# MLP down projection: a third crossed pair per group, block forms made in parts, and a new order of products and weight splits around it

A Trainium2 kernel in raw Bass, reviewed for correctness before it was run.

## The reference

~~~python
import math
import jax, jax.numpy as jnp
from jax import lax
import numpy as np
D_MODEL = 1024
BATCH = 1
SEQ = 512
DEPTH = 2
CHUNK = 64
N_META = 16
N_MIXERS = 2
D_FF = 4 * D_MODEL
EPS = 1e-6
M_HEADS = 8
M_DQK = D_MODEL // (2 * M_HEADS)
M_DV = D_MODEL // M_HEADS
M_QK = M_HEADS * M_DQK
M_V = M_HEADS * M_DV
M_IN = 2 * M_QK + 2 * M_V + 2 * M_HEADS
M_CHUNK = 64
A_HEADS = 8
A_DH = D_MODEL // (2 * A_HEADS)
A_DV = 2 * A_DH
Q_BLOCK = 128
SUBLN_EPS = 1e-5
N_MLSTM = (DEPTH + 1) // 2
N_DIFF = DEPTH // 2
kernel_name = "hybrid_mlstm_diffattn_stream_encoder"
def rmsnorm(x, g, eps=EPS):
    xf = x.astype(jnp.float32)
    y = xf * lax.rsqrt(jnp.mean(xf * xf, axis=-1, keepdims=True) + eps)
    return (y * g.astype(jnp.float32)).astype(x.dtype)
def chunk_end(p):
    if p < N_META:
        return N_META
    return N_META + ((p - N_META) // CHUNK + 1) * CHUNK
def mlstm_mixer(h, w_in, b_gate, head_gain, w_out):
    B, L, _ = h.shape
    f32 = jnp.float32
    proj = (h @ w_in).astype(f32)
    q, k, v, o, gates = jnp.split(proj, [M_QK, 2 * M_QK, 2 * M_QK + M_V, 2 * M_QK + 2 * M_V], axis=-1)
    gates = gates + b_gate.astype(f32)
    ig, fg = gates[..., :M_HEADS], gates[..., M_HEADS:]
    pad = (-L) % M_CHUNK
    Lp = L + pad
    nc = Lp // M_CHUNK
    def to_chunks(t, d):
        t = jnp.pad(t, ((0, 0), (0, pad), (0, 0)))
        return t.reshape(B, nc, M_CHUNK, M_HEADS, d).transpose(0, 3, 1, 2, 4)
    def gate_chunks(g):
        g = jnp.pad(g, ((0, 0), (0, pad), (0, 0)))
        return g.reshape(B, nc, M_CHUNK, M_HEADS).transpose(0, 3, 1, 2)
    qc = to_chunks(q, M_DQK) * (M_DQK ** -0.5)
    kc = to_chunks(k, M_DQK)
    vc = to_chunks(v, M_DV)
    igc = gate_chunks(ig)
    lfc = gate_chunks(jax.nn.log_sigmoid(fg))
    b = jnp.cumsum(lfc, axis=-1)
    b_end = b[..., -1]
    a = b_end[..., None] - b + igc
    def step(carry, inp):
        C, n, m = carry
        k_s, v_s, a_s, be = inp
        m_new = jnp.maximum(be + m, jnp.max(a_s, axis=-1))
        decay = jnp.exp(be + m - m_new)
        w = jnp.exp(a_s - m_new[..., None])
        C_new = decay[..., None, None] * C + jnp.einsum('bhs,bhsd,bhse->bhde', w, k_s, v_s)
        n_new = decay[..., None] * n + jnp.einsum('bhs,bhsd->bhd', w, k_s)
        return (C_new, n_new, m_new), (C, n, m)
    init = (jnp.zeros((B, M_HEADS, M_DQK, M_DV), f32),
            jnp.zeros((B, M_HEADS, M_DQK), f32),
            jnp.zeros((B, M_HEADS), f32))
    xs = (kc.transpose(2, 0, 1, 3, 4), vc.transpose(2, 0, 1, 3, 4),
          a.transpose(2, 0, 1, 3), b_end.transpose(2, 0, 1))
    _, (C_prev, n_prev, m_prev) = lax.scan(step, init, xs)
    C_prev = C_prev.transpose(1, 2, 0, 3, 4)
    n_prev = n_prev.transpose(1, 2, 0, 3)
    m_prev = m_prev.transpose(1, 2, 0)
    causal = np.tril(np.ones((M_CHUNK, M_CHUNK), dtype=bool))
    log_d = jnp.where(causal, b[..., :, None] - b[..., None, :] + igc[..., None, :], -jnp.inf)
    m_inter = b + m_prev[..., None]
    m_t = jnp.maximum(m_inter, jnp.max(log_d, axis=-1))
    d_mat = jnp.exp(log_d - m_t[..., None])
    s = jnp.einsum('bhctd,bhcsd->bhcts', qc, kc) * d_mat
    inter = jnp.exp(m_inter - m_t)
    num = (inter[..., None] * jnp.einsum('bhctd,bhcde->bhcte', qc, C_prev)
           + jnp.einsum('bhcts,bhcse->bhcte', s, vc))
    den = inter * jnp.einsum('bhctd,bhcd->bhct', qc, n_prev) + jnp.sum(s, axis=-1)
    hh = num / jnp.maximum(jnp.abs(den), jnp.exp(-m_t))[..., None]
    hh = hh.transpose(0, 2, 3, 1, 4).reshape(B, Lp, M_HEADS, M_DV)[:, :L]
    hh = hh * lax.rsqrt(jnp.mean(hh * hh, axis=-1, keepdims=True) + EPS)
    hh = hh * head_gain.astype(f32).reshape(M_HEADS, M_DV)
    out = (jax.nn.sigmoid(o) * hh.reshape(B, L, M_V)).astype(h.dtype)
    return out @ w_out
def diff_attention(h, w_in, lam_vecs, head_gain, w_out, layer_idx):
    B, L, _ = h.shape
    f32 = jnp.float32
    lambda_init = 0.8 - 0.6 * math.exp(-0.3 * layer_idx)
    proj = h @ w_in
    q, k, v = jnp.split(proj, 3, axis=-1)
    q = (q.astype(f32) * (A_DH ** -0.5)).reshape(B, L, A_HEADS, 2, A_DH)
    k = k.astype(f32).reshape(B, L, A_HEADS, 2, A_DH)
    v = v.astype(f32).reshape(B, L, A_HEADS, A_DV)
    lv = lam_vecs.astype(f32)
    lam = jnp.exp(jnp.sum(lv[0] * lv[1])) - jnp.exp(jnp.sum(lv[2] * lv[3])) + lambda_init
    pos = np.arange(L)
    cid = np.where(pos < N_META, 0, 1 + (pos - N_META) // CHUNK)
    outs = []
    for s0 in range(0, L, Q_BLOCK):
        e0 = min(s0 + Q_BLOCK, L)
        ke = min(L, chunk_end(e0 - 1))
        mask = cid[None, :ke] <= cid[s0:e0, None]
        sc = jnp.einsum('bqhcd,bkhcd->bhcqk', q[:, s0:e0], k[:, :ke])
        p = jax.nn.softmax(jnp.where(mask, sc, -jnp.inf), axis=-1)
        attn = p[:, :, 0] - lam * p[:, :, 1]
        outs.append(jnp.einsum('bhqk,bkhe->bqhe', attn, v[:, :ke]))
    o = jnp.concatenate(outs, axis=1)
    o = o * lax.rsqrt(jnp.mean(o * o, axis=-1, keepdims=True) + SUBLN_EPS)
    o = o * head_gain.astype(f32).reshape(A_HEADS, A_DV) * (1.0 - lambda_init)
    return o.reshape(B, L, A_HEADS * A_DV).astype(h.dtype) @ w_out
def sq_relu_mlp(y, w_up, w_down):
    u = y @ w_up
    return jnp.square(jax.nn.relu(u)) @ w_down
def setup_inputs(seed: int = 0) -> dict:
    key = jax.random.key(seed)
    ks = jax.random.split(key, 16)
    nrm = jax.random.normal
    f32 = jnp.float32
    x = nrm(ks[0], (BATCH, SEQ, D_MODEL), f32)
    meta_tokens = nrm(ks[1], (N_META, D_MODEL), f32)
    norm_gains = 1.0 + 0.02 * nrm(ks[2], (DEPTH, 2, D_MODEL), f32)
    mlstm_w_in = nrm(ks[3], (N_MLSTM, D_MODEL, M_IN), f32) * D_MODEL ** -0.5
    ig_bias = 0.1 * nrm(ks[4], (N_MLSTM, M_HEADS), f32)
    fg_bias = jnp.linspace(3.0, 6.0, M_HEADS, dtype=f32)[None, :] + 0.1 * nrm(ks[5], (N_MLSTM, M_HEADS), f32)
    mlstm_b_gate = jnp.concatenate([ig_bias, fg_bias], axis=-1)
    mlstm_head_gain = 1.0 + 0.02 * nrm(ks[6], (N_MLSTM, M_V), f32)
    mlstm_w_out = nrm(ks[7], (N_MLSTM, M_V, D_MODEL), f32) * M_V ** -0.5
    diff_w_in = nrm(ks[8], (N_DIFF, D_MODEL, 3 * D_MODEL), f32) * D_MODEL ** -0.5
    diff_lambda = 0.1 * nrm(ks[9], (N_DIFF, 4, A_DH), f32)
    diff_head_gain = 1.0 + 0.02 * nrm(ks[10], (N_DIFF, A_HEADS * A_DV), f32)
    diff_w_out = nrm(ks[11], (N_DIFF, A_HEADS * A_DV, D_MODEL), f32) * (A_HEADS * A_DV) ** -0.5
    mlp_w_up = nrm(ks[12], (DEPTH, D_MODEL, D_FF), f32) * D_MODEL ** -0.5
    mlp_w_down = nrm(ks[13], (DEPTH, D_FF, D_MODEL), f32) * D_FF ** -0.5
    final_gain = 1.0 + 0.02 * nrm(ks[14], (D_MODEL,), f32)
    return {"x": x, "meta_tokens": meta_tokens, "norm_gains": norm_gains,
            "mlstm_w_in": mlstm_w_in, "mlstm_b_gate": mlstm_b_gate,
            "mlstm_head_gain": mlstm_head_gain, "mlstm_w_out": mlstm_w_out,
            "diff_w_in": diff_w_in, "diff_lambda": diff_lambda,
            "diff_head_gain": diff_head_gain, "diff_w_out": diff_w_out,
            "mlp_w_up": mlp_w_up, "mlp_w_down": mlp_w_down, "final_gain": final_gain}
def reference(x, meta_tokens, norm_gains, mlstm_w_in, mlstm_b_gate, mlstm_head_gain, mlstm_w_out,
              diff_w_in, diff_lambda, diff_head_gain, diff_w_out, mlp_w_up, mlp_w_down, final_gain):
    B = x.shape[0]
    meta = jnp.broadcast_to(meta_tokens.astype(x.dtype)[None], (B, N_META, D_MODEL))
    h = jnp.concatenate([meta, x], axis=1)
    for i in range(DEPTH):
        j = i // N_MIXERS
        y = rmsnorm(h, norm_gains[i, 0])
        if i % N_MIXERS == 0:
            y = mlstm_mixer(y, mlstm_w_in[j], mlstm_b_gate[j], mlstm_head_gain[j], mlstm_w_out[j])
        else:
            y = diff_attention(y, diff_w_in[j], diff_lambda[j], diff_head_gain[j], diff_w_out[j], i)
        h = h + y
        h = h + sq_relu_mlp(rmsnorm(h, norm_gains[i, 1]), mlp_w_up[i], mlp_w_down[i])
    h = rmsnorm(h, final_gain)
    return h[:, N_META:]
_drawn_inputs = setup_inputs
def setup_inputs(seed=0):
    import zlib
    import numpy as np
    out = dict(_drawn_inputs(seed))
    spreads = {}
    factors = {'mlstm_head_gain': 5.08, 'diff_lambda': 8.0, 'diff_head_gain': 7.245, 'final_gain': 2.853}
    for name, (base, spread) in spreads.items():
        noise = np.random.default_rng([zlib.crc32(name.encode()), seed]).standard_normal(out[name].shape)
        drawn = base * np.exp(spread * noise) if base else spread * noise
        out[name] = __import__('jax').numpy.asarray(drawn.astype(out[name].dtype))
    for name, factor in factors.items():
        out[name] = (out[name] * factor).astype(out[name].dtype)
    return out
~~~

## The kernel before

This version passed the check below.

Parts that the change does not touch are left out, as marked.

~~~python
from contextlib import ExitStack
import math
import concourse.bass as bass
from concourse import mybir
ALU = mybir.AluOpType
ACT = mybir.ActivationFunctionType
AX = mybir.AxisListType
F32 = mybir.dt.float32
F32R = mybir.dt.float32r
BF16 = mybir.dt.bfloat16
ds = bass.ds
P = 128
D = 1024
NMETA = 16
X = 512
T = NMETA + X
HALF = T // 2
CB = D // P
FF = 4096
GROUPS = FF // D
HEADS = 8
DQK = 64
GATE_COL = 3072
FG_ROW = 32
EPS = 1e-6
SUBLN_EPS = 1e-5
LAMBDA_INIT = 0.8 - 0.6 * math.exp(-0.3)
NEG = -1e30
SCORE_SCALE = DQK ** -0.5
NM_MAX = 28.0
RING = 4
RAW = 2
AHEAD = 2
CAME = [(0, 0, 0), (9, 9, 8)]
U_IN0, U_OUT0 = 0, 24
U_IN1, U_OUT1 = 32, 56
U_END = 64
PLAIN = 2
DOWN_FROM = 6
PAIRS = 8 * GROUPS
def is_up(i):
    return 0 <= i < PAIRS and i % 8 < 4
def crossed(i):
    return is_up(i) and i >= PLAIN or crossed_down(i)
def crossed_down(i):
    return 0 <= i < PAIRS - 8 and i % 8 >= DOWN_FROM
def sent_down(i):
    return 0 <= i < PAIRS - 8 and i % 8 >= 4
def pe_order():
    for i in range(PAIRS):
        if not crossed(i):
            yield from [(i, 0), (i, 1)]
            continue
        if not crossed(i - 1):
            yield from [(i, "A11"), (i, "A12"), (i, "S1"), (i, "S2")]
        else:
            yield from [(i, "S2"), (i, "A12")]
        if crossed(i + 1):
            yield from [(i, "S4"), (i, "S3"), (i + 1, "A11"), (i + 1, "S1"), (i, "A22")]
        else:
            yield from [(i, "S3"), (i, "S4"), (i, "A22")]
def counted(things):
    return {x: n + 1 for n, x in enumerate(things)}
DONE = counted(pe_order())
READY = counted((i, e) for i in range(PAIRS) for e in (("A1", "S14", "S23", "A22") if crossed(i) else (0, 1)))
TAKEN = counted((i, m) for i in range(PAIRS) if not sent_down(i) for m in range(2))
SENT_OUT = counted((i, m) for i in range(PAIRS) if sent_down(i) for m in range(2))
RANK = counted(i for i in range(PAIRS) if crossed(i))
COPIED = counted((i, e) for i in range(PAIRS) if crossed(i) for e in ("P1", "P5", "U2"))
ADDED = counted((i, e) for i in range(PAIRS) if crossed(i) for e in ("C22", "C1"))
SENT = counted(i for i in range(PAIRS) if sent_down(i))
STEP = (counted(("gain_t", "meta_t0", "gate_mm", "u_t", "m_spread")) | counted(("hm_rd", "ym_hi", "ucol_rd"))
        | counted(("gain_rd", "ym_made", "gwh_done", "gw_ready", "ym_lo")))
FACTOR = 6
N_DONE, N_READY, N_TAKEN, N_OUT, N_CROSSED, N_COPIED, N_ADDED, N_SENT = (
    len(x) for x in (DONE, READY, TAKEN, SENT_OUT, RANK, COPIED, ADDED, SENT))
SLOT = {"A11": 0, "A12": 1, "S2": 2, "S3": 3, "S1": 4, "S4": 5, "A22": 6}
FORM = {"S1": 0, "S2": 1, "S3": 2, "A22": 3}
BLOCK_FORM = {"S2": 0, "S1": 1, "A22": 2, "S3": 3}
BLOCK_ORDER = ("S1", "S2", "S3", "A22")
BLOCK_MADE = {"S3": 1, "S1": 2, "S2": 3, "A22": 4}
BANK = {"A12": 0, "S1": 1, "S4": 1, "A11": 2, "S2": 2, "S3": 2, "A22": 2}
C22_BANK = 3
LAST_BANKS = [0, 2, 3, 1, 0, 1, 0, 1]
def bank_set(i):
    return 4 * (i % 2)
ALL = [(0, HALF), (HALF, HALF)]
SEQ = [(NMETA, X)]
B_SUM = 6
B_S0, B_ND = 2, 6
QSPLIT = 256
PIECES = [(0, 0, 256, B_S0, 0), (1, 128, 256, B_S0, 256),
# ... lines 93 to 95 left out
DCOL = [sum(q[2] - q[1] for q in PIECES[:n]) for n in range(len(PIECES) + 1)]
DW = DCOL[-1]
D_FULL = DCOL[-2]
P_BANKS = [(B_S0, 384, 0), (B_S0 + 1, 416, 384), (B_S0 + 2, 272, 800), (B_S0 + 3, 272, 1072)]
P_CUTS = [(D_FULL, DW), (0, 800), (800, D_FULL)]
DIAG = [(DCOL[0], 128), (DCOL[1], 128), (DCOL[5], 128), (DCOL[3], 128), (DCOL[6], 16)]
B_SC, B_TR1, B_PV1 = (2, 4), 6, 7
B_V1 = B_SC[1] + 1
X_BANKS = [4, 5, 2, 3]
OUT_BANKS = [(4, 5), (6, 7), (2, 3), (4, 5)]
TAIL = 4
XH = X // 2
# ... lines 108 to 113 left out
def tail_tokens(part):
    return slice(NMETA + XH * part, NMETA + XH * (part + 1))
B_Q1 = 3
TILES0 = [(0, 128), (128, 128), (256, 128), (384, 128), (512, 16)]
TILES1 = [(16, 128), (144, 128), (272, 128), (400, 128), (0, 16)]
def wait(eng, sem, value):
    if not isinstance(value, int) or value > 0:
        eng.wait_ge(sem, value)
def heads_loop(eng, lead, step, tail=1):
# ... lines 123 to 130 left out
def exists(h):
    return not isinstance(h, int) or 0 <= h < HEADS
def program(nc, a, out):
    with ExitStack() as ctx:
# ... lines 135 to 148 left out
        h = new("h", [P, CB, T])
        blocks_f, blocks_r = (place(n, [P, 4, 4, HALF], dt, [h_at], limit) for n, dt in (("blocks_f", F32), ("blocks_r", F32R)))
        y_at = cursor[0]
        yh = new("yh", [P, CB, T], F32R)
# ... lines 153 to 258 left out
        ps = ctx.enter_context(nc.psum_tensor("ps", [P, 8, 512], F32))
        h_sum = nc.dram_tensor("h_sum", [CB, P, T], F32).ap()
        gate_rows = nc.dram_tensor("gate_rows", [2 * HEADS, T], F32).ap()
        def sem(name):
            return ctx.enter_context(nc.semaphore(name))
# ... lines 264 to 274 left out
        h_ready, yh_done, y_ready, sq_done, acc_done, sum_done, ln_done, rb_ready = sems(
            "h_ready yh_done y_ready sq_done acc_done sum_done ln_done rb_ready")
        sqa_done, ah_done, a_ready = sems("sqa_done ah_done a_ready")
        m_raw = [sem(f"m_raw{i}") for i in range(RAW)]
        m_hi, m_lo, s_made, m_done, c_done, m_evac, m_out = sems("m_hi m_lo s_made m_done c_done m_evac m_out")
# ... lines 280 to 379 left out
        def _(sp):
# ... lines 381 to 420 left out
            def mlp(layer):
                up = a["mlp_w_up"][layer]
                down = a["mlp_w_down"][layer].rearrange("(g k p) m -> g p k m", k=CB, p=P)
                for i in range(PAIRS):
# ... lines 425 to 427 left out
                    else:
                        sp.wait_ge(m_lo, layer * N_READY + READY[i - 2, "A22" if crossed(i - 2) else 1])
                    src = columns(up, g * D + 256 * j, 256) if is_up(i) else down[g, :, :, 256 * j:256 * j + 256]
                    sp.dma_start(raw[:, i % 2, :, :], src).then_inc(m_raw[i % 2], 16)
# ... lines 432 to 453 left out
        def _(pool):
# ... lines 455 to 508 left out
            def residuals(layer):
# ... lines 510 to 515 left out
                for i in range(PAIRS):
                    for m in range(2):
# ... lines 518 to 520 left out
                        pool.dma_start(h_sum[2 * (i % 8) - 8 + m, :, t0:T], ab[m][:, t0:T], accum_op=ALU.add).then_inc(h_sent[m], 16)
                pool.wait_ge(m_done, N_DONE * layer + DONE[PAIRS - 9, "A22"])
                for m in range(2):
                    pool.wait_ge(h_sent[m], 16 * N_SENT * (layer + 1))
                for q in range(4):
                    if q > 0:
                        pool.wait_ge(m_done, N_DONE * layer + DONE[PAIRS - 9 + q, "A22"])
                    pool.dma_start(h[:, 2 * q:2 * q + 2, t0:T], h_sum[2 * q:2 * q + 2, :, t0:T].rearrange("k p t -> p k t")).then_inc(h_back, 16)
            residuals(0)
            pool.wait_ge(m_done, DONE[PAIRS - 5, "A22"])
            nc.gpsimd.memset(qmask[0:64, :], NEG)
            nc.gpsimd.memset(kmask[0:64, :], 1.0).then_inc(mask_base, 1)
# ... lines 533 to 560 left out
        def _(act):
# ... lines 562 to 620 left out
            norm_factor(0, ALL, 4)
            fg = slice(FG_ROW, FG_ROW + HEADS)
            act.wait_ge(gate_dve, 1)
            nc.scalar.activation(gabs[fg, :], gx[fg, :], ACT.Abs, bias=bias_f[fg, 0:1]).then_inc(gate_act, 1)
# ... lines 625 to 760 left out
            def mlp(layer, spans):
# ... lines 762 to 765 left out
                def form_hi(i, group):
                    act.wait_ge(s_made, 4 * (ranks + RANK[i] - 1) + (3 if group == "S23" else 4))
                    act.wait_ge(m_done, items + last_use(i, "S3" if group == "S23" else "S4"))
                    rows = slice(8, 16) if group == "S23" else slice(16, 24)
                    copy(hi[1 - i % 2][:, rows, :], lof[1 - i % 2][:, rows, :]).then_inc(m_hi, 1)
                def natural_hi(i, both):
                    act.wait_ge(m_raw[i % 2], 16 * (PAIRS // 2 * layer + i // 2 + 1))
                    act.wait_ge(m_done, items + last_use(i, "A12" if both else "A22"))
                    if both:
                        copy(hi[1 - i % 2][:, 0:8, :], raw[:, i % 2, :, 0:P]).then_inc(m_hi, 1)
                    else:
                        copy(hi[1 - i % 2][:, 24:28, :], raw[:, i % 2, second_k(i), P:2 * P]).then_inc(m_hi, 1)
                def snap(i, what):
                    act.wait_ge(m_done, items + DONE[i, {"P1": "A11", "P5": "S1", "U2": "S2"}[what]])
                    if what == "P1":
                        if crossed(i - 1):
                            act.wait_ge(c_done, adds + ADDED[i - 1, "C1"])
                        elif i > PLAIN:
                            act.wait_ge(c_done, adds + ADDED[max(k for k in range(i) if crossed(k)), "C1"])
                        copy(pu[:, 0, 0:w], product_bank(layer, i, "A11")).then_inc(p_copied, 1)
                    elif what == "P5":
                        copy(p5[i % 2][:, 0:w], product_bank(layer, i, "S1")).then_inc(p_copied, 1)
                    else:
                        copy(pu[:, 1, 0:w], product_bank(layer, i, "S2")).then_inc(p_copied, 1)
                def positive(i, m):
                    if not crossed(i):
                        act.wait_ge(m_done, items + DONE[i, m])
                    else:
                        if m == 1:
                            act.wait_ge(m_done, items + DONE[i, "A22"])
                        act.wait_ge(c_done, adds + ADDED[i, "C22" if m else "C1"])
                    wait(act, ah_done, 8 * (4 * layer + i // 8) + 2 * (i % 8) + m - 1)
                    nc.scalar.activation(pair_tokens(tb[m], layer, i), pair_out(layer, i, m), ACT.Relu).then_inc(m_evac, 1)
                def squares(i, m):
# ... lines 800 to 804 left out
                    if i >= PAIRS - 8:
                        act.wait_ge(a_ready, b - 1)
                    if i == 0:
                        act.wait_ge(h_saved, 64 * (layer + 1))
                    elif i % 8 == 0:
                        act.wait_ge(m_done, items + DONE[i - 1, "A22"])
                    if i == PAIRS - 8:
                        act.wait_ge(h_sent[m], 16 * N_SENT * (layer + 1))
                    nc.scalar.activation(square_out(layer, i, m), halves(tb[m][:, t0:T]), ACT.Square).then_inc(sqa_done, 1)
                    nc.scalar.activation(ah[:, k, t0:T], tb[m][:, t0:T], ACT.Square).then_inc(ah_done, 1)
                def last_down(i, m):
                    k = 2 * (i % 8) + m - 8
                    act.wait_ge(h_ready, base_h(2 * layer + 2) + k + 1)
                    if layer == 0:
                        norm_prep(2, k, ALL)
                    else:
                        wait(act, acc_done, 32 + k)
                        nc.scalar.activation(abuf[:, NMETA:T], h[:, k, NMETA:T], ACT.Square).then_inc(sq_done, 1)
                        copy(hg[:, k, :], h[:, k, NMETA:T], gains[:, 48 + k:49 + k]).then_inc(hg_done, 1)
                def send(i, m):
                    if not crossed(i):
                        act.wait_ge(m_done, items + DONE[i, m])
                    elif m == 0:
                        act.wait_ge(c_done, adds + ADDED[i, "C1"])
                    else:
                        act.wait_ge(m_done, items + DONE[i, "A22"])
                        act.wait_ge(c_done, adds + ADDED[i, "C22"])
                    wait(act, h_sent[m], sent_before(layer, i))
                    copy(pair_tokens(ab[m], layer, i), pair_out(layer, i, m)).then_inc(m_out, 1)
                def block_hi(i, name):
                    act.wait_ge(b_made, 4 * ((GROUPS - 1) * layer + i // 8) + BLOCK_MADE[name])
                    if name in ("S3", "A22"):
                        act.wait_ge(m_done, items + DONE[i - i % 8 + DOWN_FROM - 1, 1])
                    copy(block_form(layer, name), blocks_f[:, :, BLOCK_FORM[name], 0:w]).then_inc(b_hi, 1)
                def finish(i, m):
                    if sent_down(i):
                        send(i, m)
                    elif is_up(i):
                        squares(i, m)
                    elif i >= PAIRS - 4:
                        last_down(i, m)
                def forms_hi(n):
                    act.wait_ge(t_made, 16 * layer + 16)
                    copy(th[:, n, :, 0:w], tf[:, n, :, 0:w]).then_inc(th_done, 1)
                for i in range(PAIRS):
                    if i == 0:
                        plain_hi(layer, 1, 0)
                        plain_hi(layer, 1, 1)
                        norm_factor(norm, spans)
                        for n in range(4):
                            forms_hi(n)
                    begins = crossed(i) and not crossed(i - 1)
                    if i == 1:
                        positive(0, 1)
                    if sent_down(i - 1):
                        send(i - 1, 1)
                    if sent_down(i) and i % 8 == 4:
                        squares(i - 1, 1)
                    if begins:
                        snap(i, "P1")
                        if i == PLAIN:
                            squares(0, 0)
                            squares(0, 1)
                        if not is_up(i):
                            block_hi(i, "S3")
                        snap(i, "P5")
                        if i == PLAIN:
                            squares(1, 0)
                    first_down = begins and not is_up(i)
                    if crossed(i + 1) and first_down and DOWN_FROM > 5:
                        form_hi(i + 1, "S14")
                    if crossed(i) and (begins or not is_up(i)):
                        snap(i, "U2")
                    if i == PLAIN:
                        squares(1, 1)
                    if first_down:
                        block_hi(i, "A22")
                    if crossed(i + 1) and not (first_down and DOWN_FROM > 5):
                        form_hi(i + 1, "S14")
                    if crossed(i) and is_up(i) and not begins:
                        snap(i, "U2")
                    if crossed(i + 1):
                        form_hi(i + 1, "S23")
                    if i > 1 and not in_tail(layer, i - 1) and not sent_down(i - 1) and not (sent_down(i) and i % 8 == 4) and not begins:
                        finish(i - 1, 1)
                    if crossed(i + 1):
                        natural_hi(i + 1, False)
                    elif 1 <= i < PAIRS - 1:
                        plain_hi(layer, i + 1, 1)
                    if sent_down(i) and i % 8 == DOWN_FROM - 1:
                        block_hi(i, "S1")
                        block_hi(i, "S2")
                    if not crossed(i) and not in_tail(layer, i):
                        if layer == 0 and i == PAIRS - 1:
# ... lines 899 to 904 left out
                    if i + 2 < PAIRS:
                        if crossed(i + 2):
                            natural_hi(i + 2, True)
                        else:
                            plain_hi(layer, i + 2, 0)
# ... lines 910 to 953 left out
            def step1(hd, par, pair):
# ... lines 955 to 1024 left out
                if exists(hd - 1):
                    act.wait_ge(ssq_done1, hd)
                    parts = (slice(0, X),) if exists(hd) else (slice(0, XH), slice(XH, X))
                    at = lambda c: slice(NMETA + c.start, NMETA + c.stop)
                    for c in parts:
                        nc.scalar.activation(acc[:, at(c)], ps[:, B_PV1, c], ACT.Ln, bias=eps_s[:, 0:1]).then_inc(hln_done1, 1)
# ... lines 1031 to 1035 left out
                if exists(hd - 1) and not exists(hd):
                    for n in range(2):
                        cols = slice(XH * n, XH * (n + 1))
                        act.wait_ge(z_mul1, HEADS + n)
                        copy(ah[:, HEADS - 1, NMETA + XH * n:NMETA + XH * (n + 1)], zf[:, cols]).then_inc(zh_rd1, 1)
# ... lines 1041 to 1070 left out
        def _(dve):
            V = nc.vector
# ... lines 1073 to 1087 left out
            def scaled(u, k, spans, dest, src=None):
                dve.wait_ge(unit_done, u + 1)
                V.tensor_tensor(tokens(dest, spans), src or banks(k, spans), tokens(rb[:, :], spans), ALU.mult).then_inc(evac, 1)
            dve.wait_ge(first_pe, STEP["gain_t"])
            V.tensor_copy(gains[:, 0:32], ps[:, 6, 0:32]).then_inc(first_dve, 1)
# ... lines 1093 to 1268 left out
            def residual(u, k, b, spans, ready=None, src=None):
                dve.wait_ge(unit_done, u + 1)
                ins = V.tensor_tensor(tokens(h[:, b, :], spans), src or banks(k, spans), tokens(h[:, b, :], spans), ALU.add)
                ins.then_inc(evac, 1)
                if ready is not None:
# ... lines 1274 to 1288 left out
            def y_forms(layer, norm, k):
                t0, w = mlp_shape(layer)
                kb, gain, made = k % 4, gains[:, 8 * norm + k:8 * norm + k + 1], 16 * layer
                first, second = h[:, k, t0:t0 + w], h[:, k, t0 + w:T]
                if k < 4:
# ... lines 1294 to 1296 left out
                else:
                    dve.wait_ge(t_made, made + kb + 1)
                    for f, x, other in ((1, second, tf[:, 0, kb, 0:w]), (2, second, thf[:, 3, kb, 0:w]), (3, first, tf[:, 1, kb, 0:w])):
                        if f == 3:
                            dve.wait_ge(t_made, made + 4 + 3 * kb + 1)
                        V.scalar_tensor_tensor(tf[:, f, kb, 0:w], x, gain, other, ALU.mult, ALU.subtract).then_inc(t_made, 1)
            def mlp(layer, spans):
# ... lines 1304 to 1307 left out
                def form(i, name, after):
                    made = 4 * (ranks + RANK[i] - 1)
                    r, f = raw[:, i % 2, :, :], lof[1 - i % 2]
                    k1, k2 = first_k(i), second_k(i)
                    a11, a12, a21, a22 = r[:, k1, 0:P], r[:, k2, 0:P], r[:, k1, P:2 * P], r[:, k2, P:2 * P]
                    out_rows = slice(4 * SLOT[name], 4 * SLOT[name] + 4)
                    x, y, op = {"S1": (a21, a22, ALU.add), "S3": (a11, a21, ALU.subtract),
                                "S2": (f[:, 16:20, :], a11, ALU.subtract), "S4": (a12, f[:, 8:12, :], ALU.subtract)}[name]
                    if name == "S1":
                        dve.wait_ge(m_raw[i % 2], 16 * (PAIRS // 2 * layer + i // 2 + 1))
                    wait(dve, s_made, after and made + after)
                    dve.wait_ge(m_done, items + last_use(i, name))
                    V.tensor_tensor(f[:, out_rows, :], x, y, op).then_inc(s_made, 1)
                def form_lo(i, group):
                    dve.wait_ge(s_made, 4 * (ranks + RANK[i]))
                    dve.wait_ge(m_hi, layer * N_READY + READY[i, group])
                    rows = slice(8, 16) if group == "S23" else slice(16, 24)
                    V.tensor_tensor(lo[1 - i % 2][:, rows, :], lof[1 - i % 2][:, rows, :],
                                    hi[1 - i % 2][:, rows, :].bitcast(F32), ALU.subtract).then_inc(m_lo, 1)
                def natural_lo(i, both):
                    dve.wait_ge(m_hi, layer * N_READY + READY[i, "A1" if both else "A22"])
                    rows, src = (slice(0, 8), raw[:, i % 2, :, 0:P]) if both else (slice(24, 28), raw[:, i % 2, second_k(i), P:2 * P])
                    V.tensor_tensor(lo[1 - i % 2][:, rows, :], src, hi[1 - i % 2][:, rows, :].bitcast(F32),
                                    ALU.subtract).then_inc(m_lo, 1)
                def block_of(i, m):
                    return 8 * (4 * layer + i // 8) + 2 * (i % 8) + m
                def total(i, name):
                    if name == "C1":
                        dve.wait_ge(m_done, items + DONE[i, "S4"])
                        dve.wait_ge(p_copied, copies + COPIED[i, "U2"])
                        o = x = first_row(layer, i)
                        y = pu[:, :, 0:w]
                    else:
                        dve.wait_ge(m_done, items + DONE[i, "S3"])
                        dve.wait_ge(p_copied, copies + COPIED[i, "P5"])
                        dve.wait_ge(*freed(layer, i - 2, 1))
                        o, x, y = c22_bank(layer, i), product_bank(layer, i, "S3"), p5[i % 2][:, 0:w]
                    V.tensor_tensor(o, x, y, ALU.add).then_inc(c_done, 1)
                def act_lo(i, m):
                    b, k = block_of(i, m), 2 * (i % 8) + m
                    dve.wait_ge(ah_done, b + 1)
                    V.tensor_tensor(halves(al[:, k, t0:T]), square_out(layer, i, m), halves(ah[:, k, t0:T]).bitcast(F32),
                                    ALU.subtract).then_inc(a_ready, 1)
                def block_forms(i, names):
                    made = 4 * ((GROUPS - 1) * layer + i // 8)
                    b11, b12, b21, b22 = (blocks_f[:, :, n, 0:w] for n in range(4))
                    for name in names:
                        if name == "S3":
                            dve.wait_ge(sqa_done, block_of(i - 1, 1) + 1)
                            dve.wait_ge(a_ready, block_of(i - 1, 1) + 1)
                        else:
                            dve.wait_ge(b_made, made + BLOCK_MADE[name] - 1)
                        o, x, y, op = {"S3": (b22, b22, b12, ALU.subtract), "S1": (b12, b12, b11, ALU.subtract),
                                       "S2": (b11, b22, b11, ALU.add), "A22": (b21, b21, b11, ALU.subtract)}[name]
                        V.tensor_tensor(o, x, y, op).then_inc(b_made, 1)
                def block_lo(i, name):
                    n = BLOCK_FORM[name]
                    dve.wait_ge(b_made, 4 * ((GROUPS - 1) * layer + i // 8) + (3 if name in ("S1", "S3") else 4))
                    dve.wait_ge(b_hi, form_count(layer, i, name))
                    V.tensor_tensor(blocks_r[:, :, n, 0:w], blocks_f[:, :, n, 0:w], block_form(layer, name).bitcast(F32),
                                    ALU.subtract).then_inc(b_lo, 1)
                def scale_residual():
                    dve.wait_ge(ms_rd, layer + 1)
                    for q in range(4):
                        rows = h[:, 2 * q:2 * q + 2, t_in:T]
                        V.tensor_tensor(rows, rows, ab[1][:, t_in:T].unsqueeze(1).broadcast_to([P, 2, T - t_in]),
                                        ALU.mult).then_inc(h_scaled, 1)
                def refine_factor():
                    made, ms, r = FACTOR * layer + 5, ab[1][:, t_in:T], rb[:, t_in:T]
                    dve.wait_ge(rb_ready, norm + 1)
                    V.scalar_tensor_tensor(ms, ms, -1.0, r, ALU.mult, ALU.mult).then_inc(h_scaled, 1)
                    dve.wait_ge(h_scaled, made)
                    V.scalar_tensor_tensor(r, ms, 2.0, r, ALU.add, ALU.mult).then_inc(h_scaled, 1)
                    dve.wait_ge(h_scaled, made + 1)
                def evacuate(i, m):
                    k = 2 * (i % 8) + m - 8
                    dve.wait_ge(h_back, 64 * (layer + 1))
                    dve.wait_ge(m_done, items + DONE[i, m])
                    V.tensor_tensor(tokens(tbuf, spans), pair_out(layer, i, m), tokens(h[:, k, :], spans), ALU.add).then_inc(row_sum, 1)
                    dve.wait_ge(row_sum, 8 * layer + k + 1)
                    V.tensor_tensor(h[:, k, t_in:T], tbuf[:, t_in:T], rb[:, t_in:T], ALU.mult).then_inc(m_evac, 1)
                    if i >= PAIRS - 4:
# ... lines 1390 to 1393 left out
                        else:
                            dve.wait_ge(sq_done, 32 + k + 1)
                            if k == 0:
                                V.tensor_copy(acc[:, NMETA:T], abuf[:, NMETA:T]).then_inc(acc_done, 1)
                            else:
                                dve.wait_ge(acc_done, 32 + k)
                                V.tensor_tensor(acc[:, NMETA:T], acc[:, NMETA:T], abuf[:, NMETA:T], ALU.add).then_inc(acc_done, 1)
                def forms_lo(n):
                    dve.wait_ge(th_done, 4 * layer + n + 1)
                    dve.wait_ge(t_made, 16 * layer + 16)
                    V.tensor_tensor(tl[:, n, :, 0:w], tf[:, n, :, 0:w], th[:, n, :, 0:w].bitcast(F32), ALU.subtract).then_inc(tl_done, 1)
                for i in range(PAIRS):
                    if i == 0:
                        plain_lo(layer, 1, 0)
                        plain_lo(layer, 1, 1)
                        for n in range(4):
                            forms_lo(n)
                    begins = crossed(i) and not crossed(i - 1)
                    up_before = crossed(i - 1) and is_up(i - 1)
                    if i > 0 and not is_up(i - 1) and not in_tail(layer, i - 1) and not sent_down(i - 1):
                        evacuate(i - 1, 1)
                    if sent_down(i) and i % 8 == 4:
                        act_lo(i - 1, 0)
                        act_lo(i - 1, 1)
                        block_forms(i, ("S3", "S1", "S2"))
                    if begins and not is_up(i):
                        block_lo(i, "S3")
                    if crossed(i + 1):
                        form_lo(i + 1, "S14")
                    if begins and not is_up(i):
                        total(i, "C22")
                        block_lo(i, "A22")
                    if up_before and not sent_down(i):
                        act_lo(i - 1, 0)
                    if sent_down(i) and i % 8 == 4 and DOWN_FROM > 5:
                        block_forms(i, ("A22",))
                    if sent_down(i) and i % 8 == DOWN_FROM - 1:
                        block_lo(i, "S1")
                        if DOWN_FROM == 5:
                            block_forms(i, ("A22",))
                        block_lo(i, "S2")
                    if crossed(i + 1):
                        form_lo(i + 1, "S23")
                    if crossed(i) and not (begins and not is_up(i)):
                        total(i, "C22")
                    if crossed(i) and crossed(i + 1):
                        total(i, "C1")
                    if i == PLAIN:
                        for n in range(4):
                            act_lo(n // 2, n % 2)
                    elif i > 1 and is_up(i - 1) and not sent_down(i):
                        act_lo(i - 1, 1)
                    if crossed(i) and not crossed(i + 1):
                        total(i, "C1")
                    if crossed(i + 1):
                        natural_lo(i + 1, False)
                    elif 1 <= i < PAIRS - 1:
                        plain_lo(layer, i + 1, 1)
                    if layer == 0 and i == PAIRS - 1:
                        split(U_IN1, 0)
                    if i == PLAIN:
                        refine_factor()
                    elif not is_up(i) and not in_tail(layer, i) and not sent_down(i):
                        evacuate(i, 0)
                    if crossed(i + 2):
                        natural_lo(i + 2, True)
                        form(i + 2, "S1", 0)
                        form(i + 2, "S3", 0)
                        form(i + 2, "S2", 1)
                        form(i + 2, "S4", 3)
                        if i == 0:
                            scale_residual()
                    elif i + 2 < PAIRS:
                        plain_lo(layer, i + 2, 0)
                    elif layer == 0 and i == PAIRS - 1:
                        split(U_IN1 + 1, 1)
                if layer == 0:
                    evacuate(PAIRS - 1, 1)
            out_product(0, U_OUT0, 1, ALL)
            dve.wait_ge(lamv_in, 16)
            V.tensor_tensor(lamv[:, 0, :], lamv[:, 0, :], lamv[:, 1, :], ALU.mult)
            V.tensor_tensor(lamv[:, 2, :], lamv[:, 2, :], lamv[:, 3, :], ALU.mult).then_inc(lam_dve, 1)
            dve.wait_ge(lam_dve, 1)
            V.tensor_reduce(lam[:, 0:2], lamv[:, :, :].rearrange("p (a b) d -> p a b d", b=2)[:, :, 0, :], AX.X, ALU.add).then_inc(lam_dve, 1)
            dve.wait_ge(lam_act, 1)
            V.scalar_tensor_tensor(lam[:, 4:5], lam[:, 3:4], -LAMBDA_INIT, lam[:, 2:3], ALU.add, ALU.subtract).then_inc(lam_dve, 1)
            V.tensor_scalar(gains[:, 40:48], gains[:, 40:48], 1.0 - LAMBDA_INIT, None, ALU.mult).then_inc(lam_dve, 1)
            dve.wait_ge(lam_dve, 4)
            mlp(0, ALL)
            split(U_IN1 + 2, 2)
# ... lines 1484 to 1487 left out
            def maxima(n, i):
                for c in range(2):
                    dve.wait_ge(sc_done[c], n + 1)
                    w = NMETA + P * (i + 1)
                    if i < 3:
                        V.tensor_reduce(stat[:, i % 2, c:c + 1], ps[:, B_SC[c], 0:w], AX.X, ALU.max,
                                        negate=True).then_inc(max_done[c], 1)
                    else:
                        V.tensor_reduce(stat[:, i % 2, c:c + 1], ps[:, B_SC[c]:B_SC[c] + 2, 0:HALF], AX.XY, ALU.max,
                                        negate=True).then_inc(max_done[c], 1)
            def weights(hd, n, i):
                w = NMETA + P * (i + 1)
# ... lines 1500 to 1536 left out
            def step1(hd, par, pair):
# ... lines 1538 to 1594 left out
                if exists(hd - 1):
                    for n, c in enumerate((slice(0, X),) if exists(hd) else (slice(0, XH), slice(XH, X))):
                        dve.wait_ge(rs_rd1, hd + n)
                        V.tensor_tensor(zf[:, c], zf[:, c], acc[:, NMETA + c.start:NMETA + c.stop], ALU.mult).then_inc(z_mul1, 1)
# ... lines 1599 to 1607 left out
                if exists(hd - 1) and not exists(hd):
                    for n in range(2):
                        cols = slice(NMETA + XH * n, NMETA + XH * (n + 1))
                        dve.wait_ge(zh_rd1, HEADS + n)
                        last = V.tensor_tensor(al[:, HEADS - 1, cols], zf[:, XH * n:XH * (n + 1)],
# ... lines 1613 to 1630 left out
            def tail_out(part):
                dve.wait_ge(frs, part + 1)
                for i in (2 * part, 2 * part + 1):
                    dve.wait_ge(out_t[1], i + 1)
                    for q in range(2):
                        cols = slice(XH * q, XH * (q + 1))
                        V.tensor_scalar(fin[:, i, X + XH * q:X + XH * (q + 1)], ps[:, OUT_BANKS[i][1], cols], lam[:, i:i + 1], None,
                                        ALU.mult).then_inc(fmul_dve, 1)
# ... lines 1639 to 1645 left out
        def _(pe):
# ... lines 1647 to 1665 left out
            def mean_squares(n, spans, bank=B_SUM):
                pe.wait_ge(acc_done, 8 * n + 8)
                for s, (t0, w) in enumerate(spans):
                    last = mm(ps[:, bank + s, 0:w], ones, acc[:, t0:t0 + w], start=True, stop=True)
                last.then_inc(sum_done, 1)
            def y_block(n):
# ... lines 1672 to 1833 left out
            def mlp(layer, spans):
# ... lines 1835 to 1839 left out
                def plain(i, m, first, end):
# ... lines 1841 to 1844 left out
                    for kb in range(first, end):
                        if (i, m) == (0, 0):
                            pe.wait_ge(y_ready, 8 * norm + kb + 1)
                        if not is_up(i) and i % 8 == 4 and m == 0:
                            pe.wait_ge(a_ready, 8 * (4 * layer + i // 8) + kb + 1)
                        for n, (x, y) in enumerate(((hi, mh), (hi, ml), (lo, mh))):
                            for s, (c0, cw) in enumerate(spans):
# ... lines 1852 to 1863 left out
                def product(i, name):
# ... lines 1865 to 1872 left out
                    if name in ("A11", "S1", "A12"):
                        pe.wait_ge(*freed(layer, i - 2, int(name == "A11")))
                    elif name == "A22":
                        pe.wait_ge(c_done, adds + ADDED[i, "C22"])
                    else:
                        pe.wait_ge(p_copied, copies + COPIED[i, {"S2": "P1", "S4": "P5", "S3": "U2"}[name]])
                    row = 4 * SLOT[name]
                    for kb in range(4):
# ... lines 1881 to 2117 left out
_INS = ["x", "meta_tokens", "norm_gains", "mlstm_w_in", "mlstm_b_gate", "mlstm_head_gain", "mlstm_w_out",
        "diff_w_in", "diff_lambda", "diff_head_gain", "diff_w_out", "mlp_w_up", "mlp_w_down", "final_gain"]
_OUTS = [((1, X, D), "float32")]
def kernel(**inputs):
# ... lines 2122 to 2127 left out
    for name in _INS:
        arr = _np.ascontiguousarray(inputs[name])
        arrays[f"in_{name}_dram"] = arr
        args[name] = nc.dram_tensor(f"in_{name}_dram", arr.shape, _mybir.dt.from_np(arr.dtype), kind="ExternalInput").ap()
    shape, dtype = _OUTS[0]
    out = nc.dram_tensor("out_0_dram", shape, _mybir.dt.from_np(_np.dtype(dtype)), kind="ExternalOutput").ap()
# ... lines 2134 to 2137 left out
~~~

## The change

The change widens the seven-product scheme in the down projection from two pairs per group to three by setting `DOWN_FROM` to 5, so that only pair 4 of groups 0 to 2 stays plain. To keep TensorE busy at the start of the crossed run, the next pair's `A11` and `A12` products are issued right after the first pair's. VectorE splits that pair's natural weights earlier and makes `block_lo(i + 1, "S3")` an iteration sooner. The activation block forms are made in three parts as their squares arrive, with `b_made` now counting twelve per group.

~~~diff
--- before.py
+++ after.py
@@ -35,9 +35,9 @@
 U_IN0, U_OUT0 = 0, 24
 U_IN1, U_OUT1 = 32, 56
 U_END = 64
 PLAIN = 2
-DOWN_FROM = 6
+DOWN_FROM = 5
 PAIRS = 8 * GROUPS
 def is_up(i):
     return 0 <= i < PAIRS and i % 8 < 4
 def crossed(i):
@@ -51,13 +51,21 @@
         if not crossed(i):
             yield from [(i, 0), (i, 1)]
             continue
         if not crossed(i - 1):
-            yield from [(i, "A11"), (i, "A12"), (i, "S1"), (i, "S2")]
+            yield from [(i, "A11"), (i, "A12")]
+            if not is_up(i):
+                yield from [(i + 1, "A11"), (i + 1, "A12")]
+            yield from [(i, "S1"), (i, "S2")]
+        elif is_up(i) or crossed(i - 2):
+            yield from [(i, "S2"), (i, "A12")]
         else:
-            yield from [(i, "S2"), (i, "A12")]
+            yield from [(i, "S2")]
         if crossed(i + 1):
-            yield from [(i, "S4"), (i, "S3"), (i + 1, "A11"), (i + 1, "S1"), (i, "A22")]
+            yield from [(i, "S4"), (i, "S3")]
+            if is_up(i) or crossed(i - 1):
+                yield from [(i + 1, "A11")]
+            yield from [(i + 1, "S1"), (i, "A22")]
         else:
             yield from [(i, "S3"), (i, "S4"), (i, "A22")]
 def counted(things):
     return {x: n + 1 for n, x in enumerate(things)}
@@ -831,9 +839,9 @@
                         act.wait_ge(c_done, adds + ADDED[i, "C22"])
                     wait(act, h_sent[m], sent_before(layer, i))
                     copy(pair_tokens(ab[m], layer, i), pair_out(layer, i, m)).then_inc(m_out, 1)
                 def block_hi(i, name):
-                    act.wait_ge(b_made, 4 * ((GROUPS - 1) * layer + i // 8) + BLOCK_MADE[name])
+                    act.wait_ge(b_made, 12 * ((GROUPS - 1) * layer + i // 8) + 8 + BLOCK_MADE[name])
                     if name in ("S3", "A22"):
                         act.wait_ge(m_done, items + DONE[i - i % 8 + DOWN_FROM - 1, 1])
                     copy(block_form(layer, name), blocks_f[:, :, BLOCK_FORM[name], 0:w]).then_inc(b_hi, 1)
                 def finish(i, m):
@@ -1347,23 +1355,24 @@
                     b, k = block_of(i, m), 2 * (i % 8) + m
                     dve.wait_ge(ah_done, b + 1)
                     V.tensor_tensor(halves(al[:, k, t0:T]), square_out(layer, i, m), halves(ah[:, k, t0:T]).bitcast(F32),
                                     ALU.subtract).then_inc(a_ready, 1)
-                def block_forms(i, names):
-                    made = 4 * ((GROUPS - 1) * layer + i // 8)
-                    b11, b12, b21, b22 = (blocks_f[:, :, n, 0:w] for n in range(4))
+                def block_forms(i, names, part):
+                    made = 12 * ((GROUPS - 1) * layer + i // 8) + 4 * part
+                    kb = (slice(0, 2), slice(2, 3), slice(3, 4))[part]
+                    b11, b12, b21, b22 = (blocks_f[:, kb, n, 0:w] for n in range(4))
                     for name in names:
                         if name == "S3":
-                            dve.wait_ge(sqa_done, block_of(i - 1, 1) + 1)
-                            dve.wait_ge(a_ready, block_of(i - 1, 1) + 1)
+                            dve.wait_ge(sqa_done, block_of(part + i - i % 8 + 1, 1) + 1)
+                            dve.wait_ge(a_ready, block_of(part + i - i % 8 + 1, 1) + 1)
                         else:
                             dve.wait_ge(b_made, made + BLOCK_MADE[name] - 1)
                         o, x, y, op = {"S3": (b22, b22, b12, ALU.subtract), "S1": (b12, b12, b11, ALU.subtract),
                                        "S2": (b11, b22, b11, ALU.add), "A22": (b21, b21, b11, ALU.subtract)}[name]
                         V.tensor_tensor(o, x, y, op).then_inc(b_made, 1)
                 def block_lo(i, name):
                     n = BLOCK_FORM[name]
-                    dve.wait_ge(b_made, 4 * ((GROUPS - 1) * layer + i // 8) + (3 if name in ("S1", "S3") else 4))
+                    dve.wait_ge(b_made, 12 * ((GROUPS - 1) * layer + i // 8) + 8 + (3 if name in ("S1", "S3") else 4))
                     dve.wait_ge(b_hi, form_count(layer, i, name))
                     V.tensor_tensor(blocks_r[:, :, n, 0:w], blocks_f[:, :, n, 0:w], block_form(layer, name).bitcast(F32),
                                     ALU.subtract).then_inc(b_lo, 1)
                 def scale_residual():
@@ -1414,27 +1423,28 @@
                         evacuate(i - 1, 1)
                     if sent_down(i) and i % 8 == 4:
                         act_lo(i - 1, 0)
                         act_lo(i - 1, 1)
-                        block_forms(i, ("S3", "S1", "S2"))
-                    if begins and not is_up(i):
-                        block_lo(i, "S3")
+                        block_forms(i, ("S3", "S1", "S2"), 2)
                     if crossed(i + 1):
                         form_lo(i + 1, "S14")
                     if begins and not is_up(i):
                         total(i, "C22")
                         block_lo(i, "A22")
                     if up_before and not sent_down(i):
                         act_lo(i - 1, 0)
                     if sent_down(i) and i % 8 == 4 and DOWN_FROM > 5:
-                        block_forms(i, ("A22",))
+                        block_forms(i, ("A22",), 2)
                     if sent_down(i) and i % 8 == DOWN_FROM - 1:
+                        natural_lo(i + 2, True)
                         block_lo(i, "S1")
                         if DOWN_FROM == 5:
-                            block_forms(i, ("A22",))
+                            block_forms(i, ("A22",), 2)
                         block_lo(i, "S2")
                     if crossed(i + 1):
                         form_lo(i + 1, "S23")
+                    if i < PAIRS - 8 and i % 8 == 3:
+                        block_forms(i, ("S3", "S1", "S2", "A22"), 0)
                     if crossed(i) and not (begins and not is_up(i)):
                         total(i, "C22")
                     if crossed(i) and crossed(i + 1):
                         total(i, "C1")
@@ -1444,20 +1454,25 @@
                     elif i > 1 and is_up(i - 1) and not sent_down(i):
                         act_lo(i - 1, 1)
                     if crossed(i) and not crossed(i + 1):
                         total(i, "C1")
+                    if i < PAIRS - 8 and i % 8 == 3:
+                        block_forms(i, ("S3", "S1", "S2", "A22"), 1)
                     if crossed(i + 1):
                         natural_lo(i + 1, False)
                     elif 1 <= i < PAIRS - 1:
                         plain_lo(layer, i + 1, 1)
+                    if sent_down(i) and i % 8 == DOWN_FROM - 1:
+                        block_lo(i + 1, "S3")
                     if layer == 0 and i == PAIRS - 1:
                         split(U_IN1, 0)
                     if i == PLAIN:
                         refine_factor()
                     elif not is_up(i) and not in_tail(layer, i) and not sent_down(i):
                         evacuate(i, 0)
                     if crossed(i + 2):
-                        natural_lo(i + 2, True)
+                        if not (sent_down(i) and i % 8 == DOWN_FROM - 1):
+                            natural_lo(i + 2, True)
                         form(i + 2, "S1", 0)
                         form(i + 2, "S3", 0)
                         form(i + 2, "S2", 1)
                         form(i + 2, "S4", 3)
~~~

## The check

The check is the build for the chip, then a run in the instruction-level simulator with its race detector on. The run must end, and the outputs must be finite and agree with the reference within bounds. The ways it can end:

A. it passes
B. a data race: two accesses to the same memory (SBUF, PSUM or DRAM) that nothing orders, a PSUM bank conflict among them
C. a semaphore race: a wait that different increments can meet, or an increment or clear that is not ordered with a wait and can change what the wait sees
D. deadlock or hang: instructions wait on each other for ever, whether the build finds the cycle, the simulator stops, or the run times out
E. NaN or inf turns up in an output or on the way
F. wrong values: finite, but they differ from the reference by more than the check allows
G. a read of memory that was never written or still holds another tile's data, or an access out of bounds
H. the build refuses the kernel: no space, an operand or instruction that the hardware rules do not allow, or a check of the builder such as low-precision accumulation
I. the chip stops the program with an error

## The review, before the run

Group 0 is traced here; groups 1 and 2 and layer 1 repeat it.

**Product order.** With `DOWN_FROM = 5` the order is (4,0), (4,1), (5,A11), (5,A12), (6,A11), (6,A12), (5,S1), (5,S2), (5,S4), (5,S3), (6,S1), (5,A22), (6,S2), (6,S4), (6,S3), (7,A11), (7,S1), (6,A22), and so on. Each of the seven products of pairs 5, 6 and 7 appears once. `DONE` is derived from the same generator, so its waits follow the new order.

**PSUM.** (6,A11) and (6,A12) use the even set and wait on `freed(layer, i - 2, ...)` for pair 4. P1 of pair 6 stays in its bank until `snap(6, "P1")`, which waits for C1 of pair 5 before it overwrites `pu`. Safe.

**Block forms.** `b_made` gets 4 + 4 + 4 increments per group.
- `block_hi` waits for 8 + `BLOCK_MADE`, and `block_lo` for 8 + 3 or 8 + 4.
- Within a part each form waits for the previous one.
- `block_lo` runs S1, S2, S3, A22, as `BLOCK_ORDER` lists them.
- The T2 form that A22 reads is consumed before `block_lo(i, "S2")` replaces it.
- Part slices 0:2, 2:3 and 3:4 match pairs 0-1, 2 and 3 if a `kb` row belongs to one pair. `square_out` is not shown, so this is a small residual doubt.

**Deadlock.** At trip 4, DVE's early `natural_lo(6, True)` needs ACT to pass `block_hi` S1 and S2, the plain pair's evacuation and `natural_hi(6, True)`.
- Those need part 2 of `b_made`, already issued, and PE's pair 4, whose `a_ready` counts also come earlier.
- `block_lo(5, "S3")` needs ACT's `snap(5, "P1")`, hence only (5,A11).
- PE's (6,A11) needs `natural_lo(5, False)`, which precedes `block_lo(5, "S3")`.

No cycle found.

**`m_lo`, the place that deserves the least trust.** The definition of `READY` is unchanged, and it counts A1(5), S14(5), S23(5), A22(5), A1(6). Let A1(5) be r, so the table gives:
- S14(5) = r+1
- S23(5) = r+2
- A22(5) = r+3
- A1(6) = r+4

At `i = 4`, `sent_down(i) and i % 8 == DOWN_FROM - 1` now issues `natural_lo(i + 2, True)` before `form_lo(i + 1, "S23")` and `natural_lo(i + 1, False)`. The real increments are therefore:
- S14(5) → r+1
- A1(6) → r+2
- S23(5) → r+3
- A22(5) → r+4

ACT keeps the old order, so `m_hi` still agrees with the table.

PE survives if, as the scheme implies, `product` waits on `READY`. Its (6,A11) would wait for r+4 before it reaches (5,S1) or (5,S2), and by then all four splits exist.

SP does not survive. To refill the raw weights for pair 7 it runs `sp.wait_ge(m_lo, layer * N_READY + READY[i - 2, "A22" if crossed(i - 2) else 1])`. Pair 5 is now crossed, so this is r+3, which `form_lo(5, "S23")` satisfies. SP then issues `sp.dma_start(raw[:, i % 2, :, :], src)` into `raw[:, 1]`.

The next DVE instruction, `natural_lo(5, False)`, still reads `raw[:, 1, second_k(5), P:2P]`. Its own increment is r+4, and SP does not wait for it.

ACT's read of those bytes is covered, since the early `natural_lo(6, True)` waited for the whole of `m_hi`. The four forms of pair 5 are earlier on DVE. Only this one VectorE read is unordered with the DMA write, and no other wait in the shown SP loop covers it.

In time the read probably finishes first: about 512 fp32 elements per partition against a DMA that the Trainium skill's DMA page gives roughly 0.6 µs to first byte. The values may well be right, but the race detector should see two accesses with no path between them. Before the change, pair 5 was plain and its last split held its tabled place, so the same wait was exact.

**Numerics.** The same forms are used on one more pair per group, so a small rounding change is expected.

Chances: A 11%, B 76%, C 2%, D 5%, E 1%, F 3%, G 1%, H 1%, I 0%.

Forecast: B

## The result

The version failed with a data race.

~~~text
RaceCondition: Single-core race (core 0)
WRITE(raw_58) without proper synchronization with prior op READ(raw_58) which is DVE instruction #431, but this WRITE is only synchronized with DVE instructions through #430. The current op is SDMA packets on HWDGE queue of SP (qSPDynamicHW) engines 0,1,2,3,4,5,6,7,8,9,10,11,12,13,14,15 (#52 on engine 0).
Prior Instruction I-4173 : DVE TensorTensor wait:S[m_hi]>=18 out=[dt.float32r@lo0_112_set+3072:[[3584, 128], [1, 512]]] in=[dt.float32@raw_58_set+2432:[[4096, 128], [512, 4], [1, 128]], dt.float32@hi0_111_set+3072:[[3584, 128], [1, 512]]] op=AluOpType.subtract  update:S[m_lo]++1
Current Instruction I-253 :  SP DMACopy wait:S[m_lo]>=18 out=[dt.float32@raw_58_set+2048:[[4096, 128], [256, 8], [1, 256]]] in=[dt.float32@in_mlp_w_down_dram_set+768:[[1024, 128], [131072, 8], [1, 256]]] queue=qSPDynamicHW mode=Copy oob_is_err=True cce_op=AluOpType.bypass single_packet=False ant_dge_precooked=True  update:S[m_raw1]+=16
~~~

## The repair

A later version passed the same check. Against the failing version:

~~~diff
--- before.py
+++ after.py
@@ -46,22 +46,22 @@
     return 0 <= i < PAIRS - 8 and i % 8 >= DOWN_FROM
 def sent_down(i):
     return 0 <= i < PAIRS - 8 and i % 8 >= 4
 def pe_order():
     for i in range(PAIRS):
         if not crossed(i):
             yield from [(i, 0), (i, 1)]
             continue
         if not crossed(i - 1):
-            yield from [(i, "A11"), (i, "A12")]
+            yield from [(i, "A11"), (i, "A12"), (i, "S1")]
             if not is_up(i):
                 yield from [(i + 1, "A11"), (i + 1, "A12")]
-            yield from [(i, "S1"), (i, "S2")]
+            yield from [(i, "S2")]
         elif is_up(i) or crossed(i - 2):
             yield from [(i, "S2"), (i, "A12")]
         else:
             yield from [(i, "S2")]
         if crossed(i + 1):
             yield from [(i, "S4"), (i, "S3")]
             if is_up(i) or crossed(i - 1):
                 yield from [(i + 1, "A11")]
             yield from [(i + 1, "S1"), (i, "A22")]
@@ -1429,23 +1429,19 @@
                         form_lo(i + 1, "S14")
                     if begins and not is_up(i):
                         total(i, "C22")
                         block_lo(i, "A22")
                     if up_before and not sent_down(i):
                         act_lo(i - 1, 0)
                     if sent_down(i) and i % 8 == 4 and DOWN_FROM > 5:
                         block_forms(i, ("A22",), 2)
                     if sent_down(i) and i % 8 == DOWN_FROM - 1:
-                        natural_lo(i + 2, True)
                         block_lo(i, "S1")
-                        if DOWN_FROM == 5:
-                            block_forms(i, ("A22",), 2)
-                        block_lo(i, "S2")
                     if crossed(i + 1):
                         form_lo(i + 1, "S23")
                     if i < PAIRS - 8 and i % 8 == 3:
                         block_forms(i, ("S3", "S1", "S2", "A22"), 0)
                     if crossed(i) and not (begins and not is_up(i)):
                         total(i, "C22")
                     if crossed(i) and crossed(i + 1):
                         total(i, "C1")
                     if i == PLAIN:
@@ -1456,18 +1452,21 @@
                     if crossed(i) and not crossed(i + 1):
                         total(i, "C1")
                     if i < PAIRS - 8 and i % 8 == 3:
                         block_forms(i, ("S3", "S1", "S2", "A22"), 1)
                     if crossed(i + 1):
                         natural_lo(i + 1, False)
                     elif 1 <= i < PAIRS - 1:
                         plain_lo(layer, i + 1, 1)
                     if sent_down(i) and i % 8 == DOWN_FROM - 1:
+                        natural_lo(i + 2, True)
+                        block_forms(i, ("A22",), 2)
+                        block_lo(i, "S2")
                         block_lo(i + 1, "S3")
                     if layer == 0 and i == PAIRS - 1:
                         split(U_IN1, 0)
                     if i == PLAIN:
                         refine_factor()
                     elif not is_up(i) and not in_tail(layer, i) and not sent_down(i):
                         evacuate(i, 0)
                     if crossed(i + 2):
                         if not (sent_down(i) and i % 8 == DOWN_FROM - 1):
~~~

## Which parts matter

Each of these was run through the same check:

- only the part of the repair at lines 55 to 58 (from `yield from [(i, "A11"), (i, "A12")]`) of the failing version: failed with a data race, as before
- only the part of the repair at lines 1438 to 1442 (from `natural_lo(i + 2, True)`) of the failing version: deadlocked ("DeadlockException: Deadlock detected! / simulate(): machine quiescent with 8 timeline(s) still parked — deadlock: /   core 0 I-1391: parked on SemWait { wait: SyncWait { sync_type: semaphore, id: 143, ant_name: Some("m_done"), wait_mode: sem_ge_imm, wait_value: Some(25), wait_reg: None }, receive_overhead_ns: 8 }")
- only the part of the repair at lines 1465 to 1465 (from `block_lo(i + 1, "S3")`) of the failing version: failed with a data race ("RaceCondition: Single-core race (core 0) / READ(blocks_f_50) without proper synchronization with prior op WRITE(blocks_r_51) which is DVE instruction #429, but this READ is only synchronized with DVE instructions through #428. / Prior Instruction I-4168 : DVE TensorTensor wait:S[b_hi]>=2 out=[dt.float32r@blocks_r_51_set:[[4224, 128], [1056, 4], [1, 264]]] in=[dt.float32@blocks_f_50_set:[[4224, 128], [1056, 4], [1, 264]], dt.float32@yl_53_set+264:[[4224, 128], [528, 4], [1, 264]]] op=AluOpType.subtract  update:S[b_lo]++1")
- the repair without its part at lines 55 to 58 (from `yield from [(i, "A11"), (i, "A12")]`) of the failing version: passed the check
- the repair without its part at lines 1438 to 1442 (from `natural_lo(i + 2, True)`) of the failing version: failed with a data race ("RaceCondition: Single-core race (core 0) / READ(blocks_f_50) without proper synchronization with prior op WRITE(blocks_r_51) which is DVE instruction #429, but this READ is only synchronized with DVE instructions through #428. / Prior Instruction I-4168 : DVE TensorTensor wait:S[b_hi]>=2 out=[dt.float32r@blocks_r_51_set:[[4224, 128], [1056, 4], [1, 264]]] in=[dt.float32@blocks_f_50_set:[[4224, 128], [1056, 4], [1, 264]], dt.float32@yl_53_set+264:[[4224, 128], [528, 4], [1, 264]]] op=AluOpType.subtract  update:S[b_lo]++1")
- the repair without its part at lines 1465 to 1465 (from `block_lo(i + 1, "S3")`) of the failing version: deadlocked ("DeadlockException: Deadlock detected! / simulate(): machine quiescent with 7 timeline(s) still parked — deadlock: /   core 0 I-1393: parked on SemWait { wait: SyncWait { sync_type: semaphore, id: 143, ant_name: Some("m_done"), wait_mode: sem_ge_imm, wait_value: Some(26), wait_reg: None }, receive_overhead_ns: 8 }")

## Why

**The lines.** The fault is the early `natural_lo(i + 2, True)` under `if sent_down(i) and i % 8 == DOWN_FROM - 1:` in VectorE's loop. The definition of the order table `READY` was left unchanged. `m_lo` is a bare count, and a threshold from `READY` is sure to mean "this split is done" as long as VectorE makes the splits in table order.

**The arithmetic, layer 0, group 0.** `READY` gives pairs 0 and 1 the counts 1 to 4, pair 2 5 to 8, pair 3 9 to 12, and plain pair 4 13 and 14. Pair 5 has A1 = 15, S14 = 16, S23 = 17 and A22 = 18, and (6, A1) is 19. In trip `i = 4` the changed code increments in another order:

- `form_lo(5, "S14")`: 16
- `natural_lo(6, True)`: 17
- `form_lo(5, "S23")`: 18
- `natural_lo(5, False)`: 19

**The message.** For pair 7 SP waits on `READY[5, "A22"]`, which is 18; the message prints `wait:S[m_lo]>=18`. `form_lo(5, "S23")`, DVE #430, satisfies it. SP may then start the DMA into `raw[:, 1]` (`raw_58_set+2048`). DVE #431 is `natural_lo(5, False)`: it writes rows 24 to 27 of `lo[0]` (`lo0_112_set+3072`) and reads `raw[:, 1, second_k(5), P:2 * P]` (`raw_58_set+2432`). Its own increment is the 19th, and nothing else shown makes SP wait for it. Hence "only synchronized with DVE instructions through #430".

**The repair.** Two parts belong together. The one at lines 1438 to 1442 takes `natural_lo(i + 2, True)` out of the early place. The one at line 1465 puts it back after `natural_lo(i + 1, False)`. The four increments then come in table order, count 18 means the last read of pair 5's raw weights, and SP's unchanged wait is exact. This cures the race, because the DMA now waits for the read's own increment. The repair without the part at lines 55 to 58 still passed.

**What the part runs show.**

- Removal alone deadlocks on `m_done` 25. The guard `if not (sent_down(i) and i % 8 == DOWN_FROM - 1):` skips the usual call, so A1(6) is never split. In PE's order (6, A11) and (6, A12) stand before (5, S1), which is number 25. PE, it appears, is held at (6, A11), and the waiter for (5, S1) waits behind it.
- Removal with the part at lines 55 to 58 moves (5, S1) ahead to 23. The parked wait becomes 26, which is (5, S2), still behind pair 6's products.
- Addition alone runs the calls twice. The part of the message shown does not name the reader; by reading, it is the second `block_forms(i, ("A22",), 2)`, which reads `b11` after `block_lo(i, "S2")` (#429) has overwritten that memory through `blocks_r`. Its `b_made` wait does not cover that write. This is a new race made by the duplicate. By reading, the `raw` race is still there; the message names one race.
- The part at lines 55 to 58, the new product order, has nothing to do with the fault: alone it leaves the race as before.

**Not settled.** The two needed parts also move `block_forms(i, ("A22",), 2)` and `block_lo(i, "S2")`. Their order relative to each other is kept and neither raises `m_lo`, so by reading their move is not needed. Moving only `natural_lo(i + 2, True)` was not run. PE's exact `m_lo` waits are in omitted lines.

## On a chip

Yes, it could do harm: nothing orders the DMA into `raw[:, 1]` with VectorE's read of it, and if the new weights land first, the low part for pair 5's A22 becomes pair 7's weights minus pair 5's high part. The margin is thin: the Trainium skill's "DMA: Bandwidth & Descriptors" gives about 0.6 µs to first byte on this path, and its "VectorE: DVE Perf Modes" measures 691 ns for an fp32 two-tensor add of 512 elements, the size of this subtract. No run on a chip is shown.

## The review in hindsight

The review forecast B and named the right pair of accesses: SP's refill for pair 7 against `natural_lo(5, False)` in `raw[:, 1]`. What decided it was writing VectorE's real increment order beside `READY` (r+1 to r+4, with r = 15) instead of trusting the table. It then asked of PE and SP what their thresholds now meant. PE survives, if `product` waits on `READY` in the omitted lines, because its wait for (6, A11) comes before (5, S1) and (5, S2); SP does not. The tool's 18, #430 and #431 match those steps exactly.

It also closed the neighbouring suspicion correctly. ACT's read of the same bytes is ordered, because the early `natural_lo(6, True)` waits for the `m_hi` count that follows it.

One real flaw is the timing remark, "In time the read probably finishes first". It set 512 elements against 0.6 µs without giving the read a time. The Vector engine page's 691 ns for that size makes it close, so "The values may well be right" had little support. The forecast did not depend on it.

## What to carry to other kernels

When a semaphore's thresholds come from a table of the order of work, moving one producing instruction changes what the thresholds between its new place and its old one mean. Write the real increment order beside the table and recheck each consumer, above all a DMA that refills a buffer by that count. One consumer may be protected by an earlier, higher wait while another is not. When moving a call, remove the old place and add the new one together: here removal alone deadlocked, and the duplicate made a new race.
